# A change to a kernel

A Trainium2 kernel in raw Bass. Each change is traced through the code before it is run; then its result is given, and at the end why.

## The inputs

From the reference program:

~~~python
D_MODEL = 1024
BATCH = 1
SEQ = 1024
DEPTH = 1
D_MIX = 1024
HEAD_DIM = 64
BLOCK = 128
A_HEADS = 8
A_KV_HEADS = 2
A_REP = A_HEADS // A_KV_HEADS
A_WIDTH = A_HEADS * HEAD_DIM
WINDOW = 128
B_HEADS = 8
B_NOPE = 64
B_ROPE = 32
B_V = 64
B_WIDTH = B_HEADS * B_V
Q_LORA = 384
KV_LORA = 256
ROPE_BASE = 10000.0
EPS = 1e-6
IN_SIZES = (
    A_WIDTH,
    A_KV_HEADS * HEAD_DIM,
    A_KV_HEADS * HEAD_DIM,
    A_WIDTH,
    Q_LORA,
    KV_LORA,
    B_ROPE,
    B_WIDTH,
)
IN_COLS = int(sum(IN_SIZES))
kernel_name = "hymba_swa_sink_alibi_mla_encoder"
_drawn_inputs = setup_inputs
def setup_inputs(seed: int = 0) -> dict:
    key = jax.random.key(seed)
    ks = jax.random.split(key, 12)
    f32 = jnp.float32
    x = jax.random.normal(ks[0], (BATCH, SEQ, D_MODEL), f32)
    norm_mix = 1.0 + 0.01 * jax.random.normal(ks[1], (DEPTH, D_MODEL), f32)
    w_in = jax.random.normal(ks[2], (DEPTH, D_MODEL, IN_COLS), f32) * D_MODEL ** -0.5
    attn_sink = 0.5 * jax.random.normal(ks[3], (DEPTH, A_HEADS), f32)
    q_a_norm = 1.0 + 0.01 * jax.random.normal(ks[4], (DEPTH, Q_LORA), f32)
    w_uq = jax.random.normal(ks[5], (DEPTH, Q_LORA, B_HEADS * (B_NOPE + B_ROPE)), f32) * Q_LORA ** -0.5
    kv_a_norm = 1.0 + 0.01 * jax.random.normal(ks[6], (DEPTH, KV_LORA), f32)
    w_ukv = jax.random.normal(ks[7], (DEPTH, KV_LORA, B_HEADS * (B_NOPE + B_V)), f32) * KV_LORA ** -0.5
    w_out = jax.random.normal(ks[8], (DEPTH, D_MIX, D_MODEL), f32) * D_MIX ** -0.5
    final_norm = 1.0 + 0.01 * jax.random.normal(ks[9], (D_MODEL,), f32)
    return {"x": x, "norm_mix": norm_mix, "w_in": w_in, "attn_sink": attn_sink,
            "q_a_norm": q_a_norm, "w_uq": w_uq, "kv_a_norm": kv_a_norm, "w_ukv": w_ukv,
            "w_out": w_out, "final_norm": final_norm}
def setup_inputs(seed=0):
    import zlib
    import numpy as np
    out = dict(_drawn_inputs(seed))
    spreads = {}
    factors = {'norm_mix': 8.0, 'attn_sink': 8.0, 'q_a_norm': 8.0, 'kv_a_norm': 8.0, 'final_norm': 5.694}
    for name, (base, spread) in spreads.items():
        noise = np.random.default_rng([zlib.crc32(name.encode()), seed]).standard_normal(out[name].shape)
        drawn = base * np.exp(spread * noise) if base else spread * noise
        out[name] = __import__('jax').numpy.asarray(drawn.astype(out[name].dtype))
    for name, factor in factors.items():
        out[name] = (out[name] * factor).astype(out[name].dtype)
    return out
~~~

## The kernel

This version passes the check below. Parts that the changes do not touch are left out, as marked.

~~~python
from contextlib import ExitStack
import numpy as np
import concourse.bass as bass
from concourse import mybir
F32 = mybir.dt.float32
F32R = mybir.dt.float32r
ALU = mybir.AluOpType
ACT = mybir.ActivationFunctionType
AX = mybir.AxisListType
P = 128
SEQ = 1024
D = 1024
NT = SEQ // P
KT = D // P
HALF = 512
HEADS = 8
HD = 64
GROUPS = 2
REP = HEADS // GROUPS
ROPE = 32
HR = ROPE // 2
QK = HD + ROPE
# ... lines 23 to 29 left out
B_SCALE = QK ** -0.5
# ... lines 31 to 35 left out
GB = KR + ROPE
NA = P + QL
NW = NA + KVL + ROPE
# ... lines 39 to 41 left out
POOL_HEADS = [3, 2, 2] + [2 if u in ACT_UNITS else 3 for u in range(3, 16)]
SLOPE = [2.0 ** -(h + 1) for h in range(HEADS)]
def f(ap):
# ... lines 45 to 54 stand in the diff
    lt_scr = nc.dram_tensor("lat_scratch", [NT, 4, Q32, 4, LT * Q32], F32, kind="Internal").ap()
    with ExitStack() as ctx:
        def sem(name):
            return ctx.enter_context(nc.semaphore(name))
        def at(name, kb, shape, dt=F32):
            return nc.alloc_sbuf_tensor_at(name, shape, dt, offset=BASE + int(kb * 1024))
        ident = at("ident", 0, [P, P])
        stat = at("stat", 0.5, [P, 96])
        sinkb = at("sinkb", 0.875, [P, HEADS])
# ... lines 64 to 84 left out
        latT_hi = at("latT_hi", 165, [P, LT, SEQ], F32R)
        latT_lo = at("latT_lo", 185, [P, LT, SEQ], F32R)
        x_blk = [at(f"x_blk{i}", kb, [P, 4, KT, Q32]) for i, kb in enumerate((147, 161))]
        uq_raw = at("uq_raw", 115, [P, QLT, HEADS, QK])
        uq_hi = at("uq_hi", 124.5, [P, QLT, 6, P], F32R)
        uq_lo = at("uq_lo", 133.5, [P, QLT, 6, P], F32R)
        ukv_raw = at("ukv_raw", 65, [P, KVLT, HEADS, P])
        uk_hi = at("uk_hi", 73, [P, KVLT, HEADS, HD], F32R)
# ... lines 93 to 99 stand in the diff
        k_hi2 = at("k_hi2", 97, [P, GROUPS, SEQ], F32R)
        k_lo2 = at("k_lo2", 105, [P, GROUPS, SEQ], F32R)
# ... lines 102 to 106 left out
        p_w = at("p_w", 142, [P, 2, REP, 3 * P])
# ... lines 108 to 117 left out
        q_1 = at("q_1", 65, [P, 2, SEQ], F32R)
        q_2 = at("q_2", 73, [P, 2, SEQ], F32R)
        k_1 = at("k_1", 81, [P, 2, SEQ], F32R)
# ... lines 121 to 132 stand in the diff
        o_b = at("o_b", 197, [P, 2, HALF])
        def operand(name, kbs):
            return [at(f"{name}{k}", kb, [P, HALF], F32R) for k, kb in enumerate(kbs)]
        SETS = [
# ... lines 137 to 158 left out
        ps = ctx.enter_context(nc.psum_tensor("ps", [P, 8, HALF], F32))
# ... lines 160 to 174 left out
        s_lblk, s_lout, s_lhi, s_latT = (sem(n) for n in (
            "lat_blocks_turned", "lat_blocks_stored", "latT_hi_ready", "latT_ready"))
        s_lin = [sem(f"latT_in{i}") for i in range(2)]
# ... lines 178 to 184 stand in the diff
        s_gh, s_g, s_ga, s_ge = sem("last_gated_half"), sem("gated_done"), sem("gated_act"), sem("gated_evacuated")
        s_ws, s_wm, s_wnm, s_we, s_wrd, s_wp = (sem(n) for n in (
            "w_scores", "w_max", "w_negmax", "w_exp", "w_recip", "w_probs_pool"))
# ... lines 188 to 201 stand in the diff
            "b_transposed", "b_pT_hi", "b_pT_lo", "b_pv", "b_o_lo", "b_o", "b_y"))
        s_woi = [sem(f"wo_in{i}") for i in range(4)]
# ... lines 204 to 215 left out
        UP = []
        for half in range(2):
            UP += [("q", j, half) for j in range(4)] + [("r", 0, half), ("r", 1, half)]
            if half == 0:
                UP += [("kr", 0, i) for i in range(2)]
# ... lines 221 to 238 stand in the diff
        N_WIN_JOB = 2 * (NM - 5)
        def beside(s):
# ... lines 241 to 248 left out
        W_UNITS = NT * GROUPS
        W_FIRST = [sum(len(w_keys(v)) for v in range(u)) for u in range(W_UNITS + 1)]
# ... lines 251 to 257 left out
        SET_OF = (0, 1, 2, 0, 1, 2, 0)
        T_OF = {P7: 3, P6: 2, P4: 4, P5: 1}
        WT_POOL, WT_PARTS = (2, 3, 5, 6), (3, 6, 9, 11)
        def wait_product(eng, i):
            eng.wait_ge(s_pp, 4 * (i + 1))
# ... lines 263 to 288 left out
        def _(sp):
# ... lines 290 to 293 left out
            def load_wn(k):
                if k >= 3:
                    sp.wait_ge(s_wnr, 2 * (k - 2))
                rows = w_in[k * P:(k + 1) * P, :]
# ... lines 298 to 334 left out
            def move_lat(t):
                sp.wait_ge(s_lblk, t + 1)
                for q in range(4):
                    sp.dma_start(lt_scr[t, :, :, q, :].rearrange("a p c -> p a c"),
                                 lat_b[q * Q32:(q + 1) * Q32].rearrange("p a k c -> p a (k c)")).then_inc(s_lout, 16)
                sp.wait_ge(s_lout, 64 * (t + 1))
                sp.dma_start(lat[:, t % 2, :], lt_scr[t].rearrange("a p q c -> (a p) (q c)")).then_inc(s_lin[t % 2], 16)
            for t in range(NT - 1):
                move_lat(t)
                if t == 0:
                    sp.wait_ge(s_wnr, 2 * KT)
                    sp.dma_start(uq_raw[:, :, :, :],
                                 w_uq.rearrange("(k p) (h c) -> p k h c", p=P, c=QK)).then_inc(s_uqi, 16)
# ... lines 348 to 352 left out
            sp.dma_start(r_q[:, :, HALF:SEQ], rope_q[:, :, HALF:SEQ]).then_inc(s_ukvi, 16)
            def load_w(m):
                if m >= 2:
                    sp.wait_ge(s_wr, m - 1)
                elif m == 0:
                    sp.wait_ge(s_uq, 1)
                sp.dma_start(w_raw[:, m % 2, :, :],
                             w_in[:, M_COLS[m]:M_COLS[m] + P].rearrange("(k p) c -> p k c", p=P)) \
                    .then_inc(s_w[m % 2], 16)
# ... lines 362 to 380 stand in the diff
                if k == 0:
                    sp.wait_ge(s_up, len(UP))
# ... lines 383 to 386 left out
            def store_wt(k):
                for i in range(4):
                    dst = t_scr[:, i, k * P:(k + 1) * P, :]
                    sp.wait_ge(s_wth, 4 * k + i + 1)
                    sp.dma_start(dst[0], f(wt_hi[:, i, :])).then_inc(s_wto[i], 16)
                    sp.wait_ge(s_wtl, 4 * k + i + 1)
                    sp.dma_start(dst[1], f(wt_lo[:, i, :])).then_inc(s_wto[i], 16)
# ... lines 394 to 406 left out
            load_w(8)
            store_wt(3)
# ... lines 409 to 470 stand in the diff
            sp.wait_ge(s_sp2, HEADS)
            for k in range(4):
                sp.dma_start(wo_raw2[:, k, :], w_out[(4 + k) * P:(5 + k) * P, :]).then_inc(s_woi2, 16)
            def load_again(i, tile, th, c):
                src = x[th * HALF:(th + 1) * HALF, c * HALF:(c + 1) * HALF]
                sp.dma_start(tile, src.rearrange("(t p) c -> p t c", p=P)).then_inc(s_xa[i], 16)
            def load_parts(i, part):
                t = T_OF[i]
                for k in range(4):
                    dst = f(SETS[SET_OF[i]][2 + part][k][:, :])
                    sp.dma_start(dst, t_scr[part, t - 1, k * P:(k + 1) * P, :]).then_inc(s_tin[t], 16)
            for i in range(4):
                sp.wait_ge(s_wto[i], 32 * 4)
            sp.wait_ge(s_bs, B_UNITS)
            load_parts(P7, 0)
            sp.wait_ge(s_bpv, B_GROUPS - 1)
# ... lines 487 to 489 left out
            sp.wait_ge(s_bpv, B_GROUPS)
# ... lines 491 to 513 left out
        def _(pool):
            def split(raw, hi, lo, done_hi, n_hi, done):
                nc.gpsimd.tensor_scalar(hi, raw, 1.0, 1.0, ALU.mult, ALU.mult).then_inc(done_hi, 1)
                pool.wait_ge(done_hi, n_hi)
                last = nc.gpsimd.tensor_tensor(lo, raw, f(hi), ALU.subtract)
                if done is not None:
                    last.then_inc(done, 1)
                return last
# ... lines 522 to 532 left out
            for part in range(2):
                for k in range(QLT):
                    for dst, c, w in ((slice(0, 4), 0, HD), (4, HD, HR), (5, HD + HR, HR)):
                        hi, lo = uq_hi[:, k, dst, :], uq_lo[:, k, dst, :]
                        if w == HD:
                            hi, lo = (a.rearrange("p a (b c) -> p (a b) c", c=w) for a in (hi, lo))
                        else:
                            hi, lo = (a.rearrange("p (b c) -> p b c", c=w) for a in (hi, lo))
                        raw = uq_raw[:, k, :, c:c + w]
# ... lines 542 to 549 left out
            for part in range(2):
                for k in range(KVLT):
                    for hi, lo, c in ((uk_hi, uk_lo, 0), (uv_hi, uv_lo, HD)):
                        raw = ukv_raw[:, k, :, c:c + HD]
# ... lines 554 to 557 left out
                last.then_inc(s_ukvh if part == 0 else s_ukv, 1)
                if part == 0:
                    pool.wait_ge(s_ukvh, 1)
            def split_w(m):
                pool.wait_ge(s_w[m % 2], 16 * (m // 2 + 1))
                if m < 2:
                    pool.wait_ge(s_up, N_Q)
# ... lines 565 to 567 left out
            def probs_w(u):
                pool.wait_ge(s_wrd, u + 1)
                w = len(w_keys(u)) * P
                for r in range(POOL_HEADS[u]):
                    nc.gpsimd.tensor_scalar(p_w[:, u % 2, r, 0:w], p_w[:, u % 2, r, 0:w], w_col(5, u)[:, r:r + 1],
                                            1.0, ALU.mult, ALU.mult).then_inc(s_wp, 1)
            def gate_w(u):
# ... lines 575 to 578 left out
                    pool.wait_ge(s_ge, N_WIN_JOB + 1 + (n >= NT // 2))
                pool.wait_ge(s_wo, u + 1)
# ... lines 581 to 586 stand in the diff
                    pool.wait_ge(s_wtl, 4 * k)
                b11, b12, b21, b22 = (wt_raw[:, i, c:c + HALF] for i in range(2) for c in (0, HALF))
                t1, t2, t3, t4 = (wt_sum[:, i, :] for i in range(4))
                nc.gpsimd.tensor_tensor(t1, b12, b11, ALU.subtract).then_inc(s_wts, 1)
                nc.gpsimd.tensor_tensor(t3, b22, b12, ALU.subtract).then_inc(s_wts, 1)
                pool.wait_ge(s_wts, 4 * k + 1)
# ... lines 593 to 665 stand in the diff
                                        ALU.mult, ALU.mult).then_inc(s_bp, 1)
            def gate_b(j, c):
                pool.wait_ge(s_bo, 4 * j + c + 3)
                if j == 0 and c == 0:
                    pool.wait_ge(s_ge, 2 * NM)
                y = Y[:, 4 + j, c * HALF:(c + 1) * HALF]
                nc.gpsimd.tensor_tensor(y, y, o_b[:, c, :], ALU.mult).then_inc(s_by, 1)
            def first_b_hi(k):
                pool.wait_ge(s_woi[k], 16)
                nc.gpsimd.tensor_scalar(SETS[0][2][k][:, :], B11[k], 1.0, 1.0, ALU.mult, ALU.mult).then_inc(s_bh1, 1)
            def first_b_lo(k):
                pool.wait_ge(s_bh1, k + 1)
                nc.gpsimd.tensor_tensor(SETS[0][3][k][:, :], B11[k], f(SETS[0][2][k][:, :]), ALU.subtract)
            def first_a_lo(k):
                pool.wait_ge(s_ah, k + 1)
                nc.gpsimd.tensor_tensor(SETS[0][1][k][:, :], A11[k], f(SETS[0][0][k][:, :]),
                                        ALU.subtract).then_inc(s_al1, 1)
            def b_lo(i, k, raw, n):
                hi, lo = SETS[SET_OF[i]][2][k], SETS[SET_OF[i]][3][k]
                pool.wait_ge(s_bh, n + k + 1)
                nc.gpsimd.tensor_tensor(lo[:, :], raw[k], f(hi[:, :]), ALU.subtract).then_inc(s_bl, 1)
# ... lines 687 to 694 stand in the diff
                V = U - (B_UNITS - NT)
                if V == 0:
                    pool.wait_ge(s_bs, B_UNITS - NT)
# ... lines 698 to 714 left out
            nc.gpsimd.tensor_tensor(near_g[:, :], acc(3, 1), g_fin[:, HALF:D], ALU.mult).then_inc(s_ogain, 1)
        @block.scalar
        def _(act):
            def h_hi(t, halves=range(2)):
                if t >= X_PE:
                    act.wait_ge(s_xq[t - X_PE], 16)
                    for r in range(2):
                        nc.scalar.activation(h_cols(hT_hi, t, r), x_quads(t, r), ACT.Copy).then_inc(s_hhi, 1)
# ... lines 723 to 803 left out
                    h_hi(4 + t)
            lat_hi(NT - 2)
# ... lines 806 to 823 stand in the diff
                if m == 0:
                    wait_all_stored(act)
                    for q in range(GROUPS):
                        for half in (0, HD):
                            last = nc.scalar.activation(k_hi2[half:half + HD, q, cols],
                                                        ps[HD * q:HD * (q + 1), bank, :], ACT.Copy)
                elif m < 5:
# ... lines 831 to 837 left out
            def exp_w(u, r):
                w = len(w_keys(u)) * P
                act.wait_ge(s_wm, REP * u + r + 1)
# ... lines 841 to 843 left out
            def exp_sink_w(u):
                act.wait_ge(s_wnm, u + 1)
                nc.scalar.activation(w_col(4, u), w_col(2, u), ACT.Exp).then_inc(s_we, 1)
            def pT_w_hi(c):
                act.wait_ge(s_wT, c + 1)
                if c >= 2:
                    act.wait_ge(s_wpv, c - 1)
                nc.scalar.activation(pT_wh[:, c % 2, :], ps[:, 4 + c % 2, :], ACT.Copy).then_inc(s_wTh, 1)
            def o_w_lo(u):
                act.wait_ge(s_wpv, W_FIRST[u + 1])
                if u >= 1:
                    act.wait_ge(s_wo, u)
                nc.scalar.activation(ol_w[:, :], ps[HD:P, 7, :], ACT.Copy, scale=0.5).then_inc(s_wol, 1)
            def probs_w(u):
                r, w = POOL_HEADS[u], len(w_keys(u)) * P
                act.wait_ge(s_wrd, u + 1)
                nc.scalar.activation(p_w[:, u % 2, r, 0:w], p_w[:, u % 2, r, 0:w], ACT.Copy,
                                     scale=w_col(5, u)[:, r:r + 1]).then_inc(s_wpa, 1)
# ... lines 862 to 875 left out
            for s in range(W_UNITS + 1):
                keys = range(W_FIRST[s - 1], W_FIRST[s]) if s >= 1 else []
                live = s < W_UNITS
# ... lines 879 to 914 left out
            def pT_b_hi(U, a):
                act.wait_ge(s_bT, 2 * U + a + 1)
                G = U // 4
# ... lines 918 to 986 left out
            for i, t in enumerate(OUT_ORDER):
# ... lines 988 to 995 left out
                if i == NT - 1:
                    for q, n in ((0, 3), (1, 0)):
                        act.wait_ge(s_oadd, 2 * NT + q)
                        nc.scalar.activation(sq_o[1][:, QUARTERS[q]], acc(t, 1 - c)[:, QUARTERS[q]], ACT.Square,
                                             scale=D ** -0.5, accum_out=oss[:, n:n + 1]).then_inc(s_oss, 1)
# ... lines 1001 to 1013 left out
        def _(dve):
# ... lines 1015 to 1037 left out
            def norm_x(t):
# ... lines 1039 to 1049 left out
                for a in range(2):
                    cols = slice(a * HALF, (a + 1) * HALF)
# ... lines 1052 to 1116 left out
            def rope_k(ts):
# ... lines 1118 to 1122 left out
                nc.vector.tensor_tensor(kr_r[:, ts, HR:ROPE], kr_t[:, 2, ts, :], kr_t[:, 3, ts, :],
                                        ALU.add).then_inc(s_krr, 1)
            for t in range(1, NT):
# ... lines 1126 to 1128 left out
                if t == NT - 3:
                    dve.wait_ge(s_small, 32)
                    rope_k(slice(0, NT - 3))
            rope_k(slice(NT - 3, NT))
# ... lines 1133 to 1135 left out
            for j, (kind, t, h) in enumerate(UP):
                if kind == "r" and t == 1:
                    x1, x2 = ps[:, UP_BANK[(j - 1) % 8], :], ps[:, UP_BANK[j % 8], :]
                    cos, sin = (r_q[:, i, h * HALF:(h + 1) * HALF] for i in range(2))
# ... lines 1140 to 1159 stand in the diff
                if m == 0:
                    for q in range(GROUPS):
                        for half in (0, HD):
                            last = nc.vector.tensor_tensor(k_lo2[half:half + HD, q, cols],
                                                           ps[HD * q:HD * (q + 1), bank, :],
                                                           f(k_hi2[half:half + HD, q, cols]), ALU.subtract)
                elif m < 5:
# ... lines 1167 to 1177 left out
            def max_w(u, r):
# ... lines 1179 to 1181 left out
                if u >= 2 and r == 0:
                    dve.wait_ge(s_wT, W_FIRST[u - 1])
                dve.wait_ge(s_ws, REP * u + r + 1)
# ... lines 1185 to 1188 left out
            def sink_w(u):
                g = u % GROUPS
                dve.wait_ge(s_wm, REP * (u + 1))
# ... lines 1192 to 1204 left out
            def pT_w_lo(c):
                dve.wait_ge(s_wTh, c + 1)
                nc.vector.tensor_tensor(pT_wl[:, c % 2, :], ps[:, 4 + c % 2, :], f(pT_wh[:, c % 2, :]),
                                        ALU.subtract).then_inc(s_wTl, 1)
            def o_w_sum(u):
# ... lines 1210 to 1212 left out
                for q in range(2):
                    src = ps[0:HD, 7, :].rearrange("p (a b c) -> p a b c", b=2, c=P)[:, :, q, :]
# ... lines 1215 to 1218 left out
            def lo_wt(k):
                for i in range(4):
# ... lines 1221 to 1223 left out
                    nc.vector.tensor_tensor(wt_lo[:, i, :], wt_sum[:, i, :], f(wt_hi[:, i, :]),
                                            ALU.subtract).then_inc(s_wtl, 1)
            for g in range(N_WIN_JOB):
                evac_g(g)
                if g in WT_PARTS:
# ... lines 1229 to 1237 stand in the diff
                                        ALU.subtract).then_inc(s_sp2, 1)
            for s in range(W_UNITS + 1):
                keys = range(W_FIRST[s - 1], W_FIRST[s]) if s >= 1 else []
                live = s < W_UNITS
                if live:
                    max_w(s, 0)
                if s >= 2:
# ... lines 1245 to 1252 stand in the diff
                    max_w(s, 2)
                    max_w(s, 3)
# ... lines 1255 to 1257 left out
                early = live and s % 2 == 0
# ... lines 1259 to 1273 left out
            def max_b(U):
                dve.wait_ge(s_bs, U + 1)
# ... lines 1276 to 1293 left out
            def a_lo(i, k, raw):
                hi, lo = SETS[SET_OF[i]][0][k], SETS[SET_OF[i]][1][k]
# ... lines 1296 to 1414 left out
        def _(pe):
# ... lines 1416 to 1488 left out
            for j, (kind, t, h) in enumerate(UP):
                o = ps[:, UP_BANK[j % 8], :]
                cols = slice(h * HALF, (h + 1) * HALF)
# ... lines 1492 to 1524 left out
            def gated_last(ks):
                m, cols = NM - 1, slice(HALF, SEQ)
# ... lines 1527 to 1536 left out
            def gated(g, ks):
                m, cols = g // 2, slice(g % 2 * HALF, (g % 2 + 1) * HALF)
# ... lines 1539 to 1549 left out
            def scores_w(u):
                n, g, keys = u // GROUPS, u % GROUPS, w_keys(u)
                k0, w = keys[0] * P, len(keys) * P
                if u == 0:
                    wait_up_copied(pe, len(UP) - 1)
                for r in range(REP):
                    if u >= 1:
                        pe.wait_ge(s_wm, REP * (u - 1) + r + 1)
                    q = q_st[:, REP * g + r, n * P:(n + 1) * P]
                    nc.tensor.matmul(ps[:, r, 0:w], q, k_hi2[:, g, k0:k0 + w], start=True, stop=False)
                    nc.tensor.matmul(ps[:, r, 0:w], q, k_lo2[:, g, k0:k0 + w], start=False,
                                     stop=True).then_inc(s_ws, 1)
            def turn_w(u, i):
                c = W_FIRST[u] + i
                if i == 0:
                    pe.wait_ge(s_wp, sum(POOL_HEADS[:u + 1]))
# ... lines 1566 to 1573 left out
                last.then_inc(s_wT, 1)
            def pv_w(u, i):
# ... lines 1576 to 1581 left out
                nc.tensor.matmul(ps[:, 7, :], v, pT_wl[:, c % 2, :], start=False,
                                 stop=(i == len(keys) - 1)).then_inc(s_wpv, 1)
            def full_b(U):
# ... lines 1585 to 1606 stand in the diff
                if not even:
                    last.then_inc(s_bs, 1)
            def rope_b(U):
                t, hp = U % NT, U // NT % 2
# ... lines 1611 to 1618 stand in the diff
                                            start=(i >= 2), stop=(i < 2))
                last.then_inc(s_bs, 1)
            for g in range(N_WIN_JOB):
                gated(g, range(KT))
            for s in range(W_UNITS + 1):
                g, ks = beside(s)
                n = len(w_keys(s - 1)) if s >= 1 else 0
                if s < W_UNITS:
# ... lines 1627 to 1665 left out
            def pv_b(G, part):
                hp = G // 2 % 2
# ... lines 1668 to 1683 left out
            def product(i, ks, tiles, bank0, first, cut=slice(0, HALF)):
                ah, al, bh, bl = SETS[SET_OF[i]]
                for k in ks:
# ... lines 1687 to 1697 left out
                    for t in tiles:
                        cols = slice(t * P, (t + 1) * P)
# ... lines 1700 to 1785 left out
~~~

## The check

Each version is built for the chip and then run in the instruction-level simulator with its race detector on. The run must end, and the outputs must be finite and agree with the reference within bounds. A version can fail by a data race, a semaphore race, a deadlock, NaN or inf, wrong values, a read of memory that it has not written, or a refusal by the build. The simulator fills memory that was never written with NaN and refuses most reads of bytes that still belong to an earlier tile. The race detector takes semaphore waits and drains, with what follows from them, as order. Queue order serves between TensorE's matmuls and transposes, except in the row-tile case below; on another engine it does not order a compute instruction's write after an earlier compute instruction's read, whatever the distance. It also counts as data races, when nothing orders them, two engines on one PSUM bank and 32-partition quadrant, reads included; two matmuls from different row tiles of one tiling mode into one bank and quadrant; and two Pool instructions in which different Q7 cores both read or both write the same 16 partitions, the cores being counted from each operand's start partition. A wait on an engine's compute instruction covers its earlier compute instructions. Most reads of SBUF or PSUM bytes last written under another tensor's name are refused, padding included.

## Change 1, to the kernel above

~~~diff
--- before.py
+++ after.py
@@ -45,10 +45,10 @@
     return ap.bitcast(F32)
 def encoder(nc, x, norm_mix, w_in, attn_sink, q_a_norm, w_uq, kv_a_norm, w_ukv, w_out, final_norm,
             rope_nat, rope_q, dist, out):
-    q_scr = nc.dram_tensor("q_nope_scratch", [HEADS * HD, SEQ], F32, kind="Internal").ap()
-    qr_scr = nc.dram_tensor("q_rope_scratch", [2, P, SEQ], F32, kind="Internal").ap()
-    k_scr = nc.dram_tensor("k_nope_scratch", [HEADS * HD, SEQ], F32, kind="Internal").ap()
-    kr_scr = nc.dram_tensor("k_rope_scratch", [ROPE, SEQ], F32, kind="Internal").ap()
+    q_scr = nc.dram_tensor("q_nope_scratch", [2, HEADS * HD, SEQ], F32, kind="Internal").ap()
+    qr_scr = nc.dram_tensor("q_rope_scratch", [2, P, 2, SEQ], F32, kind="Internal").ap()
+    k_scr = nc.dram_tensor("k_nope_scratch", [2, HEADS * HD, SEQ], F32, kind="Internal").ap()
+    kr_scr = nc.dram_tensor("k_rope_scratch", [2, HR, 2, SEQ], F32, kind="Internal").ap()
     t_scr = nc.dram_tensor("t_scratch", [2, 4, HALF, HALF], F32, kind="Internal").ap()
     v_scr = nc.dram_tensor("v_scratch", [SEQ, HEADS * HD], F32, kind="Internal").ap()
     xt_scr = nc.dram_tensor("x_turned_scratch", [NT - X_PE, 4, Q32, 4, KT * Q32], F32, kind="Internal").ap()
@@ -93,7 +93,8 @@
         uk_lo = at("uk_lo", 77, [P, KVLT, HEADS, HD], F32R)
         uv_hi = at("uv_hi", 81, [P, KVLT, HEADS, HD], F32R)
         uv_lo = at("uv_lo", 85, [P, KVLT, HEADS, HD], F32R)
-        stage = at("stage", 89, [P, 4, HALF])
+        stage = at("stage", 89, [P, 4, HALF], F32R)
+        stage_lo = [at(f"stage_lo{i}", kb, [P, HALF], F32R) for i, kb in enumerate((113, 205, 142.5, 144.5))]
         r_tmp = at("r_tmp", 97, [P, 4, HALF])
         r_q = at("r_q", 105, [P, 2, SEQ])
         q_st = at("q_st", 65, [P, HEADS, SEQ], F32R)
@@ -121,12 +122,8 @@
         k_2 = at("k_2", 89, [P, 2, SEQ], F32R)
         q_c = [at(f"q_c{i}", kb, [P, HALF], F32R) for i, kb in enumerate((140.5, 201))]
         k_c = at("k_c", 205, [P, HALF], F32R)
-        q_h = at("q_h", 142.5, [QK, SEQ], F32R)
-        kc_hi = at("kc_hi", 123, [P, HALF // 2], F32R)
         v_raw = at("v_raw", 97, [P, NT, HEADS * HD])
         ol_b = at("ol_b", 113, [HD, HALF])
-        q_raw = at("q_raw", 115, [QK, SEQ])
-        k_raw = at("k_raw", 119, [P, SEQ])
         vB = at("vB", 124.5, [P, 2, NT, P], F32R)
         p_b = at("p_b", 148.5, [P, 4, SEQ])
         wo_raw = at("wo_raw", 132.5, [P, 4, HALF])
@@ -178,7 +175,8 @@
         s_krr = sem("k_rope_ready")
         s_uqi, s_ukvi = sem("uq_in"), sem("ukv_and_late_rope_q_in")
         s_uqh, s_uq, s_ukvh, s_ukv = sem("uq_hi_ready"), sem("uq_ready"), sem("ukv_hi_ready"), sem("ukv_ready")
-        s_up, s_upa, s_upd = sem("up_done"), sem("up_copied_act"), sem("up_copied_dve")
+        s_up, s_upa, s_upd = sem("up_done"), sem("up_hi_ready"), sem("up_lo_ready")
+        s_rsum = sem("rope_sums_ready")
         s_st = [sem(f"stage_stored{i}") for i in range(4)]
         s_w = [sem(f"w_in{i}") for i in range(2)]
         s_wh, s_wr = sem("w_hi_ready"), sem("w_ready")
@@ -188,14 +186,11 @@
         s_wpd, s_wpa = sem("w_probs_dve"), sem("w_probs_act")
         s_wT, s_wTh, s_wTl, s_wpv, s_wol, s_wo, s_wy = (sem(n) for n in (
             "w_transposed", "w_pT_hi", "w_pT_lo", "w_pv", "w_o_lo", "w_o", "w_y"))
-        s_kci, s_kch, s_kc = sem("k_c_in"), sem("k_c_hi"), sem("k_c_ready")
-        s_dup, s_k1c = sem("q_k_rows_copied"), sem("k_rope_copied")
-        s_dup0, s_dupc0 = sem("head0_rows_copied"), sem("head0_q_c_copied")
-        s_h0, s_h0kh, s_h0q, s_h0k = (
-            sem("head0_q_hi"), sem("head0_k_hi"), sem("head0_q_split"), sem("head0_k_split"))
+        s_kci, s_qk0, s_qc0 = sem("k_c_in"), sem("head0_q_k_in"), sem("head0_q_c_in")
+        s_qk = [sem(f"q_k_in{i}") for i in range(2)]
         s_v0 = sem("v_head0_in")
-        s_vr, s_krl, s_qki = sem("v_raw_in"), sem("k_rope_in"), sem("qk_raw_in")
-        s_sph, s_sph2, s_sp, s_sp2 = sem("qk_hi_split"), sem("v_hi_split"), sem("qk_split"), sem("v_split")
+        s_vr = sem("v_raw_in")
+        s_sph2, s_sp2 = sem("v_hi_split"), sem("v_split")
         s_bs, s_bm, s_be, s_br, s_bp = (sem(n) for n in (
             "b_scores", "b_negmax", "b_exp", "b_recip", "b_probs"))
         s_bT, s_bTh, s_bTl, s_bpv, s_bol, s_bo, s_by = (sem(n) for n in (
@@ -221,18 +216,21 @@
         UP += [("k", j, half) for j in range(4) for half in range(2)]
         UP += [("v", t, 0) for t in range(NT)]
         UP_BANK = (2, 3, 4, 5, 6, 7, 0, 1)
-        BY_DVE = ("r", "v")
         UP_LAST = [max(j for j in range(len(UP)) if UP_BANK[j % 8] == b) for b in (6, 7)]
         N_Q = 1 + max(j for j, job in enumerate(UP) if job[0] in ("q", "r"))
         def wait_up_copied(eng, j):
-            dve = UP[j][0] in BY_DVE
-            n = sum(1 for k in UP[:j + 1] if (k[0] in BY_DVE) == dve)
-            if UP[j][0] == "r" and UP[j][1] == 0:
-                n += 1
-            eng.wait_ge(s_upd if dve else s_upa, n)
+            eng.wait_ge(s_upd, j + 1)
+        def stored(i, j):
+            dmas = {"kr": 4, "v": 1}
+            return 16 * sum(dmas.get(UP[k][0], 2) for k in range(i, j, 4))
+        def wait_slot(eng, j):
+            if j >= 4:
+                eng.wait_ge(s_st[j % 4], stored(j % 4, j))
         def wait_all_stored(eng):
             for i in range(4):
-                eng.wait_ge(s_st[i], 16 * len(range(i, len(UP), 4)))
+                eng.wait_ge(s_st[i], stored(i, len(UP)))
+        def hi_count(j):
+            return sum(1 for k in UP[:j + 1] if k[0] != "v")
         M_COLS = [KA] + [QA + P * i for i in range(4)] + [GA + P * i for i in range(4)] \
             + [GB + P * i for i in range(4)]
         NM = len(M_COLS)
@@ -362,19 +360,26 @@
             load_w(0)
             load_w(1)
             for j, (kind, t, h) in enumerate(UP):
-                wait_up_copied(sp, j)
-                src, cols = stage[:, j % 4, :], slice(h * HALF, (h + 1) * HALF)
-                if kind == "r":
-                    dst = qr_scr[t, :, cols]
-                elif kind == "q":
-                    dst = q_scr[t * P:(t + 1) * P, cols]
-                elif kind == "kr":
-                    dst, src = kr_scr[:, cols], stage[0:ROPE, j % 4, :]
-                elif kind == "k":
-                    dst = k_scr[t * P:(t + 1) * P, cols]
-                else:
-                    dst = v_scr[t * P:(t + 1) * P, :]
-                sp.dma_start(dst, src).then_inc(s_st[j % 4], 16)
+                cols = slice(h * HALF, (h + 1) * HALF)
+                for part in range(1 if kind == "v" else 2):
+                    if part == 0 and kind != "v":
+                        sp.wait_ge(s_upa, hi_count(j))
+                    else:
+                        sp.wait_ge(s_upd, j + 1)
+                    src = f(stage[:, j % 4, :] if part == 0 else stage_lo[j % 4][:, :])
+                    if kind == "kr":
+                        for i in range(2):
+                            sp.dma_start(kr_scr[part, :, i, cols], src[i * HR:(i + 1) * HR, :]).then_inc(s_st[j % 4], 16)
+                        continue
+                    if kind == "r":
+                        dst = qr_scr[part, :, t, cols]
+                    elif kind == "q":
+                        dst = q_scr[part, t * P:(t + 1) * P, cols]
+                    elif kind == "k":
+                        dst = k_scr[part, t * P:(t + 1) * P, cols]
+                    else:
+                        dst = v_scr[t * P:(t + 1) * P, :]
+                    sp.dma_start(dst, src).then_inc(s_st[j % 4], 16)
             sp.wait_ge(s_hT, 2 * NT)
             sp.dma_start(distb[:, :], dist).then_inc(s_dist, 16)
             def load_wt(k):
@@ -409,62 +414,51 @@
             wait_all_stored(sp)
             for i in range(4):
                 c = slice(i % 2 * HALF, (i % 2 + 1) * HALF)
-                sp.dma_start(f(k_c[i * ROPE:(i + 1) * ROPE, :]), kr_scr[:, c]).then_inc(s_kci, 16)
+                sp.dma_start(f(k_c[i * ROPE:(i + 1) * ROPE, :]),
+                             kr_scr[1, :, :, c].rearrange("p t c -> (p t) c")).then_inc(s_kci, 16)
             for m in range(9, NM):
                 load_w(m)
-            sp.wait_ge(s_wr, NM - 1)
-            for i in range(2):
-                sp.dma_start(k_raw[HD + i * ROPE:QK + i * ROPE, :], kr_scr).then_inc(s_krl, 16)
-            def load_k(h):
-                sp.dma_start(k_raw[0:HD, :], k_scr[h * HD:(h + 1) * HD, :]).then_inc(s_qki, 16)
-            def load_q(h):
-                sp.dma_start(q_raw[0:HD, :], q_scr[h * HD:(h + 1) * HD, :]).then_inc(s_qki, 16)
+            def rope_rows(part, h):
+                return qr_scr[part, h * HR:(h + 1) * HR, :, :].rearrange("p t c -> (p t) c")
+            def load_q(h, done):
+                hp, rows = h % 2, slice(h * HD, (h + 1) * HD)
+                sp.dma_start(f(q_1[0:HD, hp, :]), q_scr[1, rows, :]).then_inc(done, 16)
+                for part, r0 in ((1, HD), (0, QK)):
+                    sp.dma_start(f(q_1[r0:r0 + ROPE, hp, :]), rope_rows(part, h)).then_inc(done, 16)
                 for i in range(2):
-                    sp.dma_start(q_raw[HD + i * HR:HD + (i + 1) * HR, :],
-                                 qr_scr[i, h * HR:(h + 1) * HR, :]).then_inc(s_qki, 16)
-            load_k(0)
-            sp.wait_ge(s_wr, NM)
-            load_q(0)
+                    sp.dma_start(f(q_2[i * HD:(i + 1) * HD, hp, :]), q_scr[0, rows, :]).then_inc(done, 16)
+            def load_k(h, done):
+                hp, rows = h % 2, slice(h * HD, (h + 1) * HD)
+                sp.dma_start(f(k_1[0:HD, hp, :]), k_scr[0, rows, :]).then_inc(done, 16)
+                for part in range(2):
+                    sp.dma_start(f(k_2[HD * (1 - part):HD * (2 - part), hp, :]), k_scr[part, rows, :]).then_inc(done, 16)
+                if h < 2:
+                    for i in range(2):
+                        sp.dma_start(f(k_1[HD + i * ROPE:QK + i * ROPE, hp, :]),
+                                     kr_scr[0].rearrange("p t c -> (p t) c")).then_inc(done, 16)
+            def load_q_c(h, done):
+                for i in range(4):
+                    tiles = rope_rows(0, h).rearrange("p (a b c) -> p a b c", b=2, c=P)[:, :, i // 2, :]
+                    sp.dma_start(f(q_c[h % 2][i * ROPE:(i + 1) * ROPE, :]).rearrange("p (a c) -> p a c", c=P),
+                                 tiles).then_inc(done, 16)
+            sp.wait_ge(s_ws, REP * (W_UNITS - 1))
+            load_q(0, s_qk0)
             v_all = v_scr.rearrange("(t p) c -> p t c", p=P)
             sp.wait_ge(s_ws, REP * W_UNITS)
+            load_k(0, s_qk0)
             sp.dma_start(v_raw[:, :, 0:HD], v_all[:, :, 0:HD]).then_inc(s_v0, 16)
-            sp.wait_ge(s_h0kh, 1)
-            sp.dma_start(f(k_2[HD:P, 0, :]), f(k_1[0:HD, 0, :])).then_inc(s_dup0, 16)
-            sp.wait_ge(s_h0, 1)
-            sp.dma_start(f(q_1[QK:P, 0, :]), f(q_h[HD:QK, :])).then_inc(s_dup0, 16)
-            for i in range(2):
-                sp.dma_start(f(q_2[i * HD:(i + 1) * HD, 0, :]), f(q_h[0:HD, :])).then_inc(s_dup0, 16)
-            def copy_q_c(h, done):
-                for i in range(4):
-                    tiles = f(q_h[HD:QK, :]).rearrange("p (a b c) -> p a b c", b=2, c=P)[:, :, i // 2, :]
-                    sp.dma_start(f(q_c[h % 2][i * ROPE:(i + 1) * ROPE, :]).rearrange("p (a c) -> p a c", c=P),
-                                 tiles).then_inc(done, 16)
             sp.wait_ge(s_wm, REP * W_UNITS)
-            copy_q_c(0, s_dupc0)
-            sp.dma_start(f(k_1[HD:P, 1, :]), f(k_1[HD:P, 0, :])).then_inc(s_k1c, 16)
-            def copy_rows(h):
-                hp = h % 2
-                sp.wait_ge(s_sph, 2 * h - 1)
-                sp.dma_start(f(q_1[QK:P, hp, :]), f(q_h[HD:QK, :])).then_inc(s_dup, 16)
-                for i in range(2):
-                    sp.dma_start(f(q_2[i * HD:(i + 1) * HD, hp, :]), f(q_h[0:HD, :])).then_inc(s_dup, 16)
-                copy_q_c(h, s_dup)
-                sp.wait_ge(s_sph, 2 * h)
-                sp.dma_start(f(k_2[HD:P, hp, :]), f(k_1[0:HD, hp, :])).then_inc(s_dup, 16)
-            def load_qk(h):
-                if h >= 2:
-                    sp.wait_ge(s_sp, 2 * (h - 1))
-                elif h == 1:
-                    sp.wait_ge(s_h0q, 1)
-                    sp.wait_ge(s_h0k, 1)
-                load_q(h)
-                load_k(h)
-            load_qk(1)
+            load_q_c(0, s_qc0)
+            load_q(1, s_qk[1])
+            load_k(1, s_qk[1])
+            sp.wait_ge(s_wpv, W_FIRST[W_UNITS])
+            load_q_c(1, s_qk[1])
             sp.dma_start(v_raw[:, :, HD:], v_all[:, :, HD:]).then_inc(s_vr, 16)
-            copy_rows(1)
             for h in range(2, HEADS):
-                load_qk(h)
-                copy_rows(h)
+                sp.wait_ge(s_bs, NT * (h - 1))
+                load_q(h, s_qk[h % 2])
+                load_k(h, s_qk[h % 2])
+                load_q_c(h, s_qk[h % 2])
             sp.wait_ge(s_ge, 2 * NM)
             for k in range(4):
                 sp.dma_start(wo_raw[:, k, :], w_out[k * P:(k + 1) * P, 0:HALF]).then_inc(s_woi[k], 16)
@@ -581,6 +575,8 @@
                 y = Y[:, 2 * g:2 * g + 2, n * P:(n + 1) * P]
                 nc.gpsimd.tensor_tensor(y, y, o_w[:, u % 2, :, :], ALU.mult).then_inc(s_wy, 1)
             def sums_wt(k):
+                if k == 0:
+                    wait_all_stored(pool)
                 pool.wait_ge(s_wti, 32 * (k + 1))
                 if k >= 1:
                     pool.wait_ge(s_wth, 4 * k)
@@ -593,73 +589,26 @@
                 nc.gpsimd.tensor_tensor(t2, b22, t1, ALU.subtract).then_inc(s_wts, 1)
                 pool.wait_ge(s_wts, 4 * k + 3)
                 nc.gpsimd.tensor_tensor(t4, b21, t2, ALU.subtract).then_inc(s_wts, 1)
-            def head0_hi():
-                pool.wait_ge(s_qki, 64)
-                pool.wait_ge(s_krl, 32)
-                pool.wait_ge(s_ws, REP * W_UNITS)
-                nc.gpsimd.tensor_scalar(k_1[:, 0, :], k_raw[:, :], 1.0, 1.0, ALU.mult, ALU.mult).then_inc(s_h0kh, 1)
-                pool.wait_ge(s_wT, W_FIRST[W_UNITS - 1])
-                nc.gpsimd.tensor_scalar(q_h[:, :], q_raw[:, :], 1.0, 1.0, ALU.mult, ALU.mult).then_inc(s_h0, 1)
-                pool.wait_ge(s_h0kh, 1)
-            def head0_k_lo(c):
-                return nc.gpsimd.tensor_tensor(k_2[0:HD, 0, c], k_raw[0:HD, c], f(k_1[0:HD, 0, c]), ALU.subtract)
             for m in range(NM - 3):
                 split_w(m)
                 if m in WT_POOL:
                     sums_wt(WT_POOL.index(m))
             for s in range(W_UNITS + 2):
-                if s == W_UNITS - 1:
-                    head0_hi()
-                    pool.wait_ge(s_wnm, W_UNITS)
-                    head0_k_lo(slice(0, HALF))
                 if s < W_UNITS:
                     probs_w(s)
                 if s >= 2:
                     gate_w(s - 2)
                 if s in (3, 7, 11):
                     split_w(NM - 3 + (s - 3) // 4)
-                if s == W_UNITS - 1:
-                    head0_k_lo(slice(HALF, SEQ)).then_inc(s_h0k, 1)
-                if s == 9:
-                    pool.wait_ge(s_kci, 64)
-                    for i in range(2):
-                        c = slice(i * HALF // 2, (i + 1) * HALF // 2)
-                        if i:
-                            pool.wait_ge(s_kc, i)
-                        split(f(k_c[:, c]), kc_hi[:, :], k_c[:, c], s_kch, i + 1, s_kc)
-            def split_piece(h, i):
+            def split_v(h):
                 hp = h % 2
-                if i in (0, 3):
-                    raw, hi = (q_raw[:, :], q_h[:, :]) if i == 0 else (k_raw[0:HD, :], k_1[0:HD, hp, :])
-                    if i == 0:
-                        pool.wait_ge(s_qki, 64 * (h + 1))
-                        if h == 1:
-                            pool.wait_ge(s_dup0, 64)
-                            pool.wait_ge(s_dupc0, 64)
-                        else:
-                            pool.wait_ge(s_dup, 128 * (h - 1))
-                        if h >= 2:
-                            pool.wait_ge(s_bs, NT * (h - 1))
-                    nc.gpsimd.tensor_scalar(hi, raw, 1.0, 1.0, ALU.mult, ALU.mult).then_inc(s_sph, 1)
-                elif i < 6:
-                    c = slice((i - 1) % 3 * HALF, ((i - 1) % 3 + 1) * HALF)
-                    if i < 3:
-                        raw, hi, lo = q_raw[:, c], q_h[:, c], q_1[0:QK, hp, c]
-                    else:
-                        raw, hi, lo = k_raw[0:HD, c], k_1[0:HD, hp, c], k_2[0:HD, hp, c]
-                    if i in (1, 4):
-                        pool.wait_ge(s_sph, 2 * (h - 1) + 1 + (i == 4))
-                    last = nc.gpsimd.tensor_tensor(lo, raw, f(hi), ALU.subtract)
-                    if i in (2, 5):
-                        last.then_inc(s_sp, 1)
-                elif i == 7:
-                    if h == 1:
-                        pool.wait_ge(s_vr, 16)
-                        pool.wait_ge(s_sp2, 1)
-                    if h >= 2:
-                        pool.wait_ge(s_bpv, 2 * (h - 1))
-                    raw = v_raw[:, :, h * HD:(h + 1) * HD]
-                    split(raw, vB[:, 1 - hp, :, 0:HD], vB[:, 1 - hp, :, HD:P], s_sph2, h + 1, s_sp2)
+                if h == 1:
+                    pool.wait_ge(s_vr, 16)
+                    pool.wait_ge(s_sp2, 1)
+                else:
+                    pool.wait_ge(s_bpv, 2 * (h - 1))
+                split(v_raw[:, :, h * HD:(h + 1) * HD], vB[:, 1 - hp, :, 0:HD], vB[:, 1 - hp, :, HD:P], s_sph2, h + 1,
+                      s_sp2)
             def probs_b(U):
                 pool.wait_ge(s_br, U + 1)
                 nc.gpsimd.tensor_scalar(p_b[:, (U + 1) % 4, :], p_b[:, (U + 1) % 4, :], r_b[:, U % 4:U % 4 + 1], 0.5,
@@ -687,8 +636,8 @@
             for U in range(B_UNITS + 8):
                 if U < B_UNITS:
                     probs_b(U)
-                if U // NT + 1 < HEADS:
-                    split_piece(U // NT + 1, U % NT)
+                if U // NT + 1 < HEADS and U % NT == NT - 1:
+                    split_v(U // NT + 1)
                 G = (U - 10) // 4
                 if U >= 10 and (U - 10) % 4 == 0 and G % 4 >= 2:
                     gate_b(G // 4, G % 2)
@@ -806,18 +755,17 @@
             for j, (kind, t, h) in enumerate(UP):
                 if j == 4:
                     lat_hi(NT - 1)
-                if kind in BY_DVE:
+                if kind == "v":
                     continue
-                act.wait_ge(s_up, j + 1)
-                if j >= 4:
-                    act.wait_ge(s_st[j % 4], 16 * (j // 4))
+                if kind == "r":
+                    act.wait_ge(s_rsum, 2 * h + t + 1)
+                else:
+                    act.wait_ge(s_up, j + 1)
+                wait_slot(act, j)
                 n = ROPE if kind == "kr" else P
-                if kind == "q":
-                    nc.scalar.activation(stage[:, j % 4, :], ps[:, UP_BANK[j % 8], :], ACT.Copy,
-                                         scale=B_SCALE).then_inc(s_upa, 1)
-                else:
-                    nc.scalar.activation(stage[0:n, j % 4, :], ps[0:n, UP_BANK[j % 8], :],
-                                         ACT.Copy).then_inc(s_upa, 1)
+                raw = r_tmp[:, 2 * t, :] if kind == "r" else ps[0:n, UP_BANK[j % 8], :]
+                nc.scalar.activation(stage[0:n, j % 4, :], raw, ACT.Copy,
+                                     scale=B_SCALE if kind == "q" else 1.0).then_inc(s_upa, 1)
             def evac_g(g):
                 m, cols, bank = g // 2, slice(g % 2 * HALF, (g % 2 + 1) * HALF), g_bank(g)
                 act.wait_ge(s_g, g + 1)
@@ -1140,20 +1088,35 @@
                     dve.wait_ge(s_up, j + 1)
                     if h == 1:
                         dve.wait_ge(s_ukvi, 32)
-                        dve.wait_ge(s_upd, 2)
-                    for i in (j - 1, j):
-                        dve.wait_ge(s_st[i % 4], 16 * (i // 4))
+                        dve.wait_ge(s_upd, 6)
                     for i, (a, b) in enumerate(((x1, cos), (x2, sin), (x1, sin), (x2, cos))):
                         last = nc.vector.tensor_tensor(r_tmp[:, i, :], a, b, ALU.mult)
                     link(last)
-                    nc.vector.tensor_tensor(stage[:, (j - 1) % 4, :], r_tmp[:, 0, :], r_tmp[:, 1, :],
-                                            ALU.subtract)
-                    nc.vector.tensor_tensor(stage[:, j % 4, :], r_tmp[:, 2, :], r_tmp[:, 3, :],
-                                            ALU.add).then_inc(s_upd, 2)
-                if kind == "v":
+                    nc.vector.tensor_tensor(r_tmp[:, 0, :], r_tmp[:, 0, :], r_tmp[:, 1, :],
+                                            ALU.subtract).then_inc(s_rsum, 1)
+                    nc.vector.tensor_tensor(r_tmp[:, 2, :], r_tmp[:, 2, :], r_tmp[:, 3, :],
+                                            ALU.add).then_inc(s_rsum, 1)
+                    for i in (j - 1, j):
+                        dve.wait_ge(s_upa, hi_count(i))
+                        wait_slot(dve, i)
+                        nc.vector.tensor_tensor(stage_lo[i % 4][:, :], r_tmp[:, 2 * (i - j + 1), :], f(stage[:, i % 4, :]),
+                                                ALU.subtract).then_inc(s_upd, 1)
+                elif kind == "v":
                     dve.wait_ge(s_up, j + 1)
-                    dve.wait_ge(s_st[j % 4], 16 * (j // 4))
-                    nc.vector.tensor_copy(stage[:, j % 4, :], ps[:, UP_BANK[j % 8], :]).then_inc(s_upd, 1)
+                    wait_slot(dve, j)
+                    nc.vector.tensor_copy(f(stage[:, j % 4, :]), ps[:, UP_BANK[j % 8], :]).then_inc(s_upd, 1)
+                elif kind != "r":
+                    dve.wait_ge(s_upa, hi_count(j))
+                    wait_slot(dve, j)
+                    if j in (2, 3):
+                        dve.wait_ge(s_lout, 64 * NT)
+                    n = ROPE if kind == "kr" else P
+                    raw, hi, lo = ps[0:n, UP_BANK[j % 8], :], f(stage[0:n, j % 4, :]), stage_lo[j % 4][0:n, :]
+                    if kind == "q":
+                        nc.vector.scalar_tensor_tensor(out=lo, in0=raw, scalar=B_SCALE, in1=hi, op0=ALU.mult,
+                                                       op1=ALU.subtract).then_inc(s_upd, 1)
+                    else:
+                        nc.vector.tensor_tensor(lo, raw, hi, ALU.subtract).then_inc(s_upd, 1)
             def evac_g(g):
                 m, cols, bank = g // 2, slice(g % 2 * HALF, (g % 2 + 1) * HALF), g_bank(g)
                 dve.wait_ge(s_ga, g + 1)
@@ -1229,9 +1192,6 @@
                     lo_wt(WT_PARTS.index(g))
             dve.wait_ge(s_dist, 16)
             link(nc.vector.tensor_scalar(nsink[:, :], sinkb[:, :], -1.0, None, ALU.mult))
-            def head0_lo():
-                dve.wait_ge(s_h0, 1)
-                nc.vector.tensor_tensor(q_1[0:QK, 0, :], q_raw[:, :], f(q_h[:, :]), ALU.subtract).then_inc(s_h0q, 1)
             def first_v_lo():
                 dve.wait_ge(s_sph2, 1)
                 nc.vector.tensor_tensor(vB[:, 1, :, HD:P], v_raw[:, :, 0:HD], f(vB[:, 1, :, 0:HD]),
@@ -1245,8 +1205,6 @@
                     o_w_sum(s - 2)
                 if live:
                     max_w(s, 1)
-                if not live:
-                    head0_lo()
                 if s >= 1:
                     pT_w_lo(keys[0])
                 if live:
@@ -1585,22 +1543,15 @@
                 h, t, hp = U // NT, U % NT, U // NT % 2
                 if t == 0:
                     if h == 0:
-                        pe.wait_ge(s_h0q, 1)
-                        pe.wait_ge(s_h0kh, 1)
-                        pe.wait_ge(s_dup0, 64)
+                        pe.wait_ge(s_qk0, 16 * 10)
                     else:
-                        pe.wait_ge(s_sp, 2 * h)
-                        pe.wait_ge(s_dup, 128 * h)
-                    if h == 1:
-                        pe.wait_ge(s_k1c, 16)
+                        pe.wait_ge(s_qk[h % 2], 16 * (12 * ((h + 1) // 2) + 2 * (h % 2)))
                 if U >= 2:
                     pe.wait_ge(s_be, U - 1)
                 q, even = slice(t * P, (t + 1) * P), U % 2 == 0
                 for c in range(2):
                     nc.tensor.matmul(ps[:, 2 * (U % 2) + c, :], q_1[:, hp, q], k_1[:, hp, c * HALF:(c + 1) * HALF],
                                      start=even, stop=False)
-                if U == 0:
-                    pe.wait_ge(s_h0k, 1)
                 for c in range(2):
                     last = nc.tensor.matmul(ps[:, 2 * (U % 2) + c, :], q_2[:, hp, q],
                                             k_2[:, hp, c * HALF:(c + 1) * HALF], start=False, stop=not even)
@@ -1611,8 +1562,8 @@
                 if U >= 2:
                     pe.wait_ge(s_be, U)
                 else:
-                    pe.wait_ge(s_dupc0, 64)
-                    pe.wait_ge(s_kc, 2)
+                    pe.wait_ge(s_qc0, 64)
+                    pe.wait_ge(s_kci, 64)
                 for i in range(4):
                     r = slice(i * ROPE, (i + 1) * ROPE)
                     last = nc.tensor.matmul(ps[:, i, :], q_c[hp][r, t // 2 * P:(t // 2 + 1) * P], k_c[r, :],
~~~

### Trace

1. Hunks in order.
- The DRAM scratches `q_scr`, `qr_scr`, `k_scr`, `kr_scr` gain a leading hi/lo axis; the rope ones become row-interleaved.
- `stage` becomes F32R. `stage_lo` is new at 113, 205, 142.5 and 144.5. `q_h`, `kc_hi`, `q_raw` and `k_raw` go.
- `s_upa` and `s_upd` are redefined; `s_rsum`, `s_qk0`, `s_qc0`, `s_qk` are new; the head0, dup and q/k split semaphores go.
- `stored`, `wait_slot`, `hi_count` are new.
- SP stores two parts per job (one for v), then loads q, k and q_c directly.
- Pool loses the q/k splits and gains a wait in `sums_wt`.
- ACT writes hi, DVE writes lo; DVE loses `head0_lo`.
- PE waits in `full_b` and `rope_b` change.

2. Job list: q0..q3 (j 0–3), r0, r1 (4, 5), kr (6, 7), q (8–11), r (12, 13), k (14–21), v (22–29), 30 jobs in all. DVE increments `s_upd` once per job in order: at j=5 it handles i=4 then 5, and likewise at 13. So `eng.wait_ge(s_upd, j + 1)` names job j exactly. ACT skips only v, and `hi_count` counts the same set: j=5 gives 6, j=21 gives 22. The counts agree.

3. Do slots recycle safely? `stored(2, 14)` sums jobs 2, 6, 10: 2+4+2 DMAs, 128. The next store on slot 2 needs job 14's hi, which ACT writes only after 128, so each wait is for the full total of what has been issued. ACT and DVE both call `wait_slot`. The lo store follows DVE's read of `stage`, so that read is covered too. For v, DVE writes `stage` after `wait_slot`. No partial count can satisfy a wait.

4. Can the rope pair hang? DVE at j=5 needs `s_up` 6, writes two sums with `s_rsum`, then waits for `s_upa` 5. ACT at j=4 needs `s_rsum` 1 and slot 0 at 32, which SP provides after lo(0). ACT's j=5 needs `s_rsum` 2 and slot 1 at 32. SP goes hi4, lo4 (needs `s_upd` 5), hi5. No cycle. ACT's `lat_hi(NT - 1)` still sits after j=3, and ACT's jobs 0–3 wait for nothing from DVE, so a DVE wait on it before the loop is reachable. At j=2 `s_lout` 64·8 needs the last `move_lat`, whose call is in left-out lines.

5. r_tmp reuse at h=1: ACT's reads ended by `s_upa` 6, waited for in the first pair; DVE's own lo reads are closed by `dve.wait_ge(s_upd, 6)`. Index `2 * (i - j + 1)` gives 0 and 2, the planes of the difference and the sum. `link(last)` stays between products and sums. `s_upa` 5 carries `s_rsum` 1 back to DVE, and 6 carries 2. Closed.

6. PSUM: ACT reads the job's bank, increments `s_upa`, then DVE reads it. PE's reuse waits on `s_upd`, which follows both. For r, the product reads precede the lo. Legality: `scalar_tensor_tensor` has one PSUM input and one SBUF input, within the limit of one PSUM tensor input per VectorE instruction that the Trainium skill's PSUM page states. The scale is applied to raw before subtracting hi, matching the scaled hi.

7. New memory. `stage_lo` is 2 KiB each: 113–115 sits between `r_q` (ends 113) and `uq_raw` (115); 205–207 follows `latT_lo`'s 185–205 and is `k_c`'s place; 142.5–146.5 follows `uq_lo` (ends 142.5) and precedes `x_blk` at 147. `k_c` loads after `wait_all_stored(sp)`. `p_w` (142–154) comes under ACT's `wait_all_stored(act)` at m=0, and DVE follows through `s_ga`. `sums_wt` has its own wait. Addresses of `lat_b`, `wt_raw`, `wt_sum` and `distb` are left out, so these overlaps cannot be fully closed.

8. Contents. `kr_scr` and `qr_scr` both read back as row 2p+t, so the interleaving agrees. `q_1` gets lo nope, lo rope, hi rope at 0, 64, 96; `k_1` gets hi nope, hi rope twice. `q_2` is hi nope twice, `k_2` lo at 0 and hi at 64. `q_c` hi rope meets `k_c` lo rope. The sum is lo·hi + hi·hi + hi·lo for both parts. `k_1` rope rows are loaded for h 0 and 1 and persist per parity.

9. Load counts. Head 0: 5+5=10 against `16 * 10`. Head 1: 5+5+4=14 against 12+2. Head 2: 12; head 3: 26; head 7: 50=14+36. Equal. Overwrite for head h waits `s_bs` 8(h−1), which ends head h−2, the buffer's previous user; `rope_b(6)` precedes unit 7's increment on PE.

10. Do the early loads hit `q_st` (65–97, 4 KiB per head)? `load_q(0)` after `s_ws` 60 writes 65–69 and 73–77, heads 0 and 2. The outstanding unit 15 has g=1, heads 4–7. `load_k(0)`, over heads 4 and 6, waits for 64. Safe.

11. `q_c[0]` spans 140.5–142.5 and `p_w` starts at 142: the last half KiB is `p_w[:, 0, 0, 0:128]`, used by unit 14. The old path passed Pool's `s_wT` wait, now removed. Does `s_wm` 64 suffice? On DVE at s=15, `pT_w_lo(keys[0])` for unit 14 stands before `max_w(s, 2)` and `max_w(s, 3)`; it waits `s_wTh`, hence `s_wT` of unit 14's first chunk, which is those 128 columns. So the read is ordered before the load.

12. `full_b(0)` lost `s_h0q`, which covered DVE's reads of banks 0–3 in `max_w(15, r)`. `s_qk0` rests on `s_ws` only. What remains is PE's path: `pv_w(14, …)` for the last key needs a `pT_w_lo` which appears to come after `max_w(15, 3)`, and `turn_w(15, 0)` needs Pool's share of unit 15's probabilities through `s_wp`. Either before `full_b(0)` orders it. The call order in PE lines 1627–1665 is left out. `rope_b(0)` is covered by `s_qc0` after `s_wm` 64.

13. `load_q_c(1)` writes 201–203 after `s_wpv` at its total. That ends reads of pT tiles; if the place held `ol_w` or `o_w`, it would be too early. Those addresses are left out. Pool's `split_v` runs at U%8=7, as piece 7 did, with the same `s_vr`, `s_sp2` and `s_bpv` waits.

14. Weighing: counts, layouts, deadlock and visible overlaps close. What stays open is unseen placement, a possible race at `full_b(0)` or 201. The riskiest visible access is `q_c[0]` over `p_w`, closed by `pT_w_lo(keys[0])` before `max_w(s, 3)`. The forecast is a pass, with a data race as the alternative.

Verdict before the run: it passes the check (chance of passing: 71 in 100).

### Result

The version passed the check. It also gave the right result on a Trainium2 chip.

## Why change 1 passed

A near version failed with a semaphore race:

~~~text
SemaphoreRace: PE (I-6424) waits for semaphore $187 q_k_in >= 224, which can be met by SP (I-550) (incremented it to 16), SP (I-551) (incremented it to 32), SP (I-552) (incremented it to 48), SP (I-553) (incremented it to 64), SP (I-554) (incremented it to 80), SP (I-555) (incremented it to 96), SP (I-556) (incremented it to 112), SP (I-557) (incremented it to 128), SP (I-558) (incremented it to 144), SP (I-559) (incremented it to 160), SP (I-561) (incremented it to 176), SP (I-562) (incremented it to 192), SP (I-563) (incremented it to 208), SP (I-564) (incremented it to 224) and also by SP (I-556) (incremented it to 112), SP (I-557) (incremented it to 128), SP (I-558) (incremented it to 14 [cut]
~~~

From that version to this one:

~~~diff
--- before.py
+++ after.py
@@ -187,6 +187,6 @@
         s_wT, s_wTh, s_wTl, s_wpv, s_wol, s_wo, s_wy = (sem(n) for n in (
             "w_transposed", "w_pT_hi", "w_pT_lo", "w_pv", "w_o_lo", "w_o", "w_y"))
-        s_kci, s_qk0, s_qc0, s_qk = (
-            sem("k_c_in"), sem("head0_q_k_in"), sem("head0_q_c_in"), sem("q_k_in"))
+        s_kci, s_qk0, s_qc0 = sem("k_c_in"), sem("head0_q_k_in"), sem("head0_q_c_in")
+        s_qk = [sem(f"q_k_in{i}") for i in range(2)]
         s_v0 = sem("v_head0_in")
         s_vr = sem("v_raw_in")
@@ -450,14 +450,14 @@
             sp.wait_ge(s_wm, REP * W_UNITS)
             load_q_c(0, s_qc0)
-            load_q(1, s_qk)
-            load_k(1, s_qk)
+            load_q(1, s_qk[1])
+            load_k(1, s_qk[1])
             sp.wait_ge(s_wpv, W_FIRST[W_UNITS])
-            load_q_c(1, s_qk)
+            load_q_c(1, s_qk[1])
             sp.dma_start(v_raw[:, :, HD:], v_all[:, :, HD:]).then_inc(s_vr, 16)
             for h in range(2, HEADS):
                 sp.wait_ge(s_bs, NT * (h - 1))
-                load_q(h, s_qk)
-                load_k(h, s_qk)
-                load_q_c(h, s_qk)
+                load_q(h, s_qk[h % 2])
+                load_k(h, s_qk[h % 2])
+                load_q_c(h, s_qk[h % 2])
             sp.wait_ge(s_ge, 2 * NM)
             for k in range(4):
@@ -1546,5 +1546,5 @@
                         pe.wait_ge(s_qk0, 16 * 10)
                     else:
-                        pe.wait_ge(s_qk, 16 * (12 * h + 2))
+                        pe.wait_ge(s_qk[h % 2], 16 * (12 * ((h + 1) // 2) + 2 * (h % 2)))
                 if U >= 2:
                     pe.wait_ge(s_be, U - 1)
~~~

The easiest place to break was the completion count of the head loads, because two heads' loads can be in flight together. Head 1's 14 DMAs are issued before the loop. Head 2's loads wait only for `s_bs` 8, the end of head 0's scores, and those waited on `s_qk0`, not on head 1's loads.

In the near version both heads incremented one `s_qk`, and PE waited for 16·(12·1+2) = 224. The message gives the intended set, I-550 to I-559 and I-561 to I-564, which is 14 increments. It also gives a second set, which starts with I-556, I-557 and I-558 and leaves out I-550 to I-555; that text is then cut, and the increments that make up for the missing ones are likely head 2's loads. Head 2's early completions could fill the count while part of head 1 is missing. The Trainium skill's DMA page states the same hazard for DMAs in flight that share a semaphore, and the message applies it.

Here `load_q(h, s_qk[h % 2])` and its two companions put head 2 on the other semaphore. The next user of `s_qk[1]` is head 3, behind `sp.wait_ge(s_bs, NT * (h - 1))` = 16. Head 1's scores give that value, after PE waited for all 224. The same holds for each later head of a parity, with totals 192 for head 2, 416 for head 3 and 800 for head 7.

The trace in hindsight. Step 3's "each wait is for the full total of what has been issued" is too wide: except for v jobs, DVE's `wait_slot(dve, …)` follows its `s_upa` wait, by which time SP may have issued that job's hi store, so it is ACT's earlier wait for the same total that makes DVE's safe. Step 9 came closest to the near version's fault: it recounted 10, 14, 12, 26 and 50 DMAs correctly and tied each overwrite to `s_bs` 8(h−1). It used that wait only for buffer reuse. It did not ask whether another head's increments could meet PE's wait, which is the risk the near version shows; step 14 named `q_c[0]` over `p_w` as the riskiest access instead.

Steps 7, 12 and 13 rested on left-out lines: the places of `lat_b`, `wt_raw`, `wt_sum` and `distb`, the PE call order before `full_b(0)`, and what lies at 201. The pass settles that the checker found no race or foreign read there; it does not show which lines give the order.

To carry over. When loads for successive heads are issued ahead and signal by count, check that the next user of each semaphore is issued only after the earlier wait on it was met in full, or after the increments which that wait counts; equal totals alone do not show that.
